# A change to a kernel

A Trainium2 kernel in Tile for eight cores. Each change is traced through the code before it is run; then its result is given, and at the end why.

## The inputs

From the reference program:

~~~python
D_MODEL = 1024
BATCH = 1
SEQ = 2048
DEPTH = 1
N_META = 16
D_MIX = D_MODEL
D_CONV = D_MIX // 2
CONV_WIDTH = 31
GLA_HEADS = 4
GLA_DV = (D_MIX - D_CONV) // GLA_HEADS
GLA_DK = GLA_DV // 2
GLA_GATE_RANK = 16
GLA_TAU = 16.0
CHUNK = 64
D_FF = 4 * D_MODEL
LN_EPS = 1e-5
DEEPNORM_ALPHA = (2.0 * DEPTH) ** 0.25
DEEPNORM_BETA = (8.0 * DEPTH) ** -0.25
SPLIT_SIZES = (D_CONV, D_CONV,
               GLA_HEADS * GLA_DK, GLA_HEADS * GLA_DK,
               GLA_HEADS * GLA_DV, GLA_HEADS * GLA_DV,
               GLA_GATE_RANK)
D_IN = sum(SPLIT_SIZES)
SPLIT_IDX = tuple(int(i) for i in np.cumsum(SPLIT_SIZES)[:-1])
kernel_name = "hymba_conformer_gla_deepnorm"
_first_inputs = setup_float32
_narrow_inputs = setup_float32
~~~

The reference program's inputs, by name, type and shape, before any split over the cores:

~~~text
x: bfloat16 [1, 2048, 1024]
meta_tokens: bfloat16 [16, 1024]
ln_in_g: bfloat16 [1024]
ln_in_b: bfloat16 [1024]
w_in: bfloat16 [1, 1024, 2576]
conv_w: bfloat16 [1, 31, 512]
conv_b: bfloat16 [1, 512]
conv_ln_g: bfloat16 [1, 512]
conv_ln_b: bfloat16 [1, 512]
gate_up: bfloat16 [1, 16, 256]
gate_bias: bfloat16 [1, 256]
gla_norm_g: bfloat16 [1, 128]
w_out: bfloat16 [1, 1024, 1024]
ln1_g: bfloat16 [1, 1024]
ln1_b: bfloat16 [1, 1024]
w_ff1: bfloat16 [1, 1024, 4096]
w_ff2: bfloat16 [1, 4096, 1024]
ln2_g: bfloat16 [1, 1024]
ln2_b: bfloat16 [1, 1024]
~~~

## The kernel

This version passes the check below.

~~~python
import numpy as np
import ml_dtypes
from concourse import mybir, bass
from concourse.libnrt import PhysicalAddress, get_dma_mask_from_physical, logical_to_physical_core_id
F32 = mybir.dt.float32
BF = mybir.dt.bfloat16
U16 = mybir.dt.uint16
AF = mybir.ActivationFunctionType
OP = mybir.AluOpType
ET = mybir.EngineType
ALPHA = 2.0 ** 0.25
EPS = 1e-5
GROUPS = [list(range(8))]
KT = 8
TOK = 256
HALO = 32
NT = TOK + HALO
def input_shard_spec():
    return {}
def _tables():
    ident = np.eye(128, dtype=np.float32)
    s = np.arange(128)[:, None]
    c = np.arange(128)[None, :]
    mask = ((s // 64 == c // 64) & (s <= c)).astype(np.float32)
    stack = (np.arange(128)[:, None] % 32 == np.arange(32)[None, :]).astype(np.float32)
    consts = np.concatenate([ident, mask, stack], axis=1).astype(ml_dtypes.bfloat16)
    percore = np.zeros((8, 30), np.float32)
    for r in range(8):
        percore[r, 0] = 1.0 if r == 0 else 0.0
        percore[r, 1] = 0.0 if r == 0 else 1.0
        for p in range(2):
            for j in range(7):
                percore[r, 2 + 7 * p + j] = 1.0 if j < r else 0.0
                percore[r, 16 + 7 * p + j] = 0.0 if j < r else 1.0
    selh = np.zeros((8, 48, 32), np.float32)
    for r in range(8):
        for i in range(16):
            selh[r, i, i] = 1.0
            selh[r, 32 + i if r == 0 else 16 + i, 16 + i] = 1.0
    return consts, percore, selh.reshape(384, 32).astype(ml_dtypes.bfloat16)
def kernel(tc, ins, outs):
    nc = tc.nc
    out = outs[0][0]
    consts_np, percore_np, selh_np = _tables()
    consts_d = nc.inline_tensor(consts_np, name="consts_tab")
    percore_d = nc.inline_tensor(percore_np, name="percore_tab")
    selh_d = nc.inline_tensor(selh_np, name="selh_tab")
    pid = nc.partition_id()
    x = ins["x"][0]
    w_in = ins["w_in"][0].rearrange("(k p) c -> p k c", p=128)
    w_out = ins["w_out"][0].rearrange("(k p) c -> p k c", p=128)
    w1 = ins["w_ff1"][0].rearrange("(k p) c -> p k c", p=128)
    w2 = ins["w_ff2"][0].rearrange("(f p) c -> p f c", p=128)
    from contextlib import ExitStack
    with ExitStack() as es:
        P = es.enter_context(tc.tile_pool(name="p", bufs=1))
        W = es.enter_context(tc.tile_pool(name="w", bufs=1))
        T = es.enter_context(tc.tile_pool(name="t", bufs=2))
        E_cm = tc.tile_pool(name="e", bufs=1)
        E = E_cm.__enter__()
        PS = es.enter_context(tc.tile_pool(name="ps", bufs=8, space=bass.MemoryType.PSUM))
        es.enter_context(tc.manual_schedule())
        def ps(shape, dt=F32):
            return PS.tile(shape, dt, tag="ps", name="ps")
        V, A, G, M = nc.vector, nc.scalar, nc.gpsimd, nc.tensor
        xt = [E.tile([128, 1024], BF, name=f"x{t}", tag=("vt", "yb")[t]) for t in range(2)]
        xh = E.tile([48, 1024], BF, name="xh", tag="xh_osq")
        consts = P.tile([128, 288], BF, name="consts")
        pc = P.tile([128, 30], F32, name="pc")
        vrow = E.tile([18, 128], BF, name="vrow")
        cw = E.tile([32, 512], BF, name="cw")
        gup = E.tile([128, 256], BF, name="gup")
        vrowb = E.tile([32, 128], BF, name="vrowb")
        warm = P.tile([128, 512], BF, name="warm")
        selh = E.tile([48, 32], BF, name="selh")
        nhalf = P.tile([128, 1], F32, name="nhalf")
        G.memset(nhalf[:], -0.5)
        row = lambda ap: ap.rearrange("(r f) -> r f", f=128)
        for t in range(2):
            for q, eng in ((0, nc.sync), (1, nc.scalar)):
                eng.dma_start(xt[t][:, q * 512:(q + 1) * 512], x[bass.ds(pid * TOK + t * 128, 128), q * 512:(q + 1) * 512])
        hoff = (pid * TOK + 2048 - 32) % 2048
        nc.sync.dma_start(xh[0:32, :], x[bass.ds(hoff, 32), :])
        nc.scalar.dma_start(consts[:], consts_d[:, :])
        nc.sync.dma_start(xh[32:48, :], ins["meta_tokens"][:, :])
        nc.scalar.dma_start(vrow[0:8, :], row(ins["ln_in_g"]))
        nc.sync.dma_start(vrow[8:16, :], row(ins["ln_in_b"]))
        G.dma_start(vrow[16:18, :], row(ins["gate_bias"][0]))
        G.dma_start(selh[:], selh_d[bass.ds(pid * 48, 48), :])
        G.dma_start(pc[:], percore_d[bass.ds(pid, 1), :].partition_broadcast(128))
        V.memset(cw[:], 0.0)
        G.dma_start(cw[0:31, :], ins["conv_w"][0])
        G.memset(warm[:], 1.0)
        V.memset(gup[:], 0.0)
        voff = {"ln_in_g": 0, "ln_in_b": 8, "gate_bias": 16, "conv_b": 18, "conv_ln_g": 22, "conv_ln_b": 26, "gla_norm_g": 30, "ln1_g": 31, "ln1_b": 39}
        nvec = 29
        wg = W.tile([128, 8, 32], BF, name="wg")
        V.memset(wg[:], 0.0)
        wk = W.tile([128, 8, 256], BF, name="wk")
        wv = W.tile([128, 8, 512], BF, name="wv", tag="w8", bufs=6)
        wcv = W.tile([128, 8, 512], BF, name="wcv", tag="w8", bufs=6)
        wcg = W.tile([128, 8, 512], BF, name="wcg", tag="w8", bufs=6)
        wq = W.tile([128, 8, 256], BF, name="wq")
        wr = W.tile([128, 8, 512], BF, name="wr", tag="w8", bufs=6)
        nc.sync.dma_start(wv[:, 0:4], w_in[:, 0:4, 1536:2048])
        nc.sync.dma_start(wv[:, 4:8], w_in[:, 4:8, 1536:2048])
        nc.sync.dma_start(wg[:, :, 0:16], w_in[:, :, 2560:2576])
        nc.sync.dma_start(wk[:], w_in[:, :, 1280:1536])
        nc.sync.dma_start(wcg[:], w_in[:, :, 512:1024])
        nc.sync.dma_start(vrowb[0:4, :], row(ins["conv_b"][0]))
        nc.sync.dma_start(wcv[:], w_in[:, :, 0:512])
        nc.sync.dma_start(vrowb[4:8, :], row(ins["conv_ln_g"][0]))
        nc.sync.dma_start(vrowb[8:12, :], row(ins["conv_ln_b"][0]))
        nc.sync.dma_start(vrowb[12:13, :], row(ins["gla_norm_g"][0]))
        nc.sync.dma_start(vrowb[13:21, :], row(ins["ln1_g"][0]))
        nc.sync.dma_start(vrowb[21:29, :], row(ins["ln1_b"][0]))
        nc.sync.dma_start(wq[:], w_in[:, :, 1024:1280])
        nc.sync.dma_start(wr[:], w_in[:, :, 2048:2560])
        wo = [W.tile([128, 4, 1024], BF, name=f"wo{i}", tag="w8", bufs=6) for i in range(2)]
        for i in range(2):
            nc.sync.dma_start(wo[i][:], w_out[:, 4 * i:4 * i + 4, :])
        ident = consts[:, 0:128]
        stack = consts[:, 256:288]
        amask = consts[:, 128:256].bitcast(U16)
        epst = P.tile([128, 1], F32, name="epst")
        A.activation(epst[:], nhalf[:], AF.Softplus)
        rst = E.tile([128, NT], F32, name="rst")
        V.memset(rst[:], 1.0)
        for c in (0, 16, 32, 96, 160, 224):
            V.memset(rst[:, c:c + 1], 0.0)
        AT = [E.tile([128, 4, 128], BF, name=f"AT{h}") for h in range(2)]
        for h in range(2):
            V.memset(AT[h][:], 0.0)
        ones1 = E.tile([128, 128], BF, name="ones1")
        V.memset(ones1[:], 1.0)
        onesc = E.tile([128, 128], BF, name="onesc")
        V.memset(onesc[:], 1.0 / 512)
        onese = E.tile([128, 32], BF, name="onese")
        G.memset(onese[:], 1.0 / 128)
        kdm4 = E.tile([128, 2, 4, 32], BF, name="kdm4")
        G.memset(kdm4[:], 0.0)
        gsc = E.tile([128, 2, 7], F32, name="gsc")
        G.memset(gsc[:], 0.0)
        gini = E.tile([128, 2, 7], F32, name="gini")
        G.memset(gini[:], 0.0)
        G.memset(gini[:, :, 0:1], 1.0)
        def rstd(ve, n, w=1):
            rs = T.tile([128, w], F32, name=f"rs{w}", bufs=4)
            G.tensor_tensor(out=rs[:n], in0=ve, in1=nhalf[:n].to_broadcast([n, w]), op=OP.pow)
            return rs
        def ln_stats(srcs, n):
            st = T.tile([128, 2, 6], F32, name="st", bufs=4)
            for i, s_ in enumerate(srcs):
                V.bn_stats(st[:n, i, :], s_)
            mv = T.tile([128, 2], F32, name="mv", bufs=4)
            V.bn_aggr(mv[:n], st[:n])
            ve = T.tile([128, 1], F32, name="ve", bufs=4)
            V.tensor_scalar(out=ve[:n], in0=mv[:n, 1:2], scalar1=EPS, scalar2=None, op0=OP.add)
            return mv, rstd(ve[:n], n)
        pwarm = ps([128, 512])
        for _ in range(5):
            M.matmul(pwarm[:], lhsT=warm[:, 0:128], rhs=warm[:], start=True, stop=True)
        sT = E.tile([128, 8, NT], BF, name="sT")
        xn = [E.tile([128, 1024], BF, name=f"xn{t}", tag=f"xn{t}") for t in range(2)]
        xnh = E.tile([48, 1024], BF, name="xnh", tag="xnh_co")
        vec = P.tile([128, 48], F32, name="vec")
        ngb = P.tile([128, 2], F32, name="ngb")
        def vcol(n, i):
            return vec[:, voff[n] + i:voff[n] + i + 1]
        hsum = T.tile([48, 1], F32, name="hsum")
        hmu = T.tile([48, 1], F32, name="hmu")
        hsq = T.tile([48, 1], F32, name="hsq")
        A.activation(xnh[:], xh[:], AF.Copy, accum_out=hsum[:])
        A.activation(hmu[:], hsum[:], AF.Copy, scale=-1.0 / 1024)
        mv0, rs0 = ln_stats([xt[0][:, 0:512], xt[0][:, 512:1024]], 128)
        nb0 = T.tile([128, 1], F32, name="nb")
        st1 = T.tile([128, 2, 6], F32, name="st", bufs=4)
        V.bn_stats(st1[:, 0, :], xt[1][:, 0:512])
        V.tensor_scalar(out=nb0[:], in0=mv0[:, 0:1], scalar1=rs0[:], scalar2=-1.0, op0=OP.mult, op1=OP.mult)
        V.tensor_scalar(out=xn[0][:, 0:512], in0=xt[0][:, 0:512], scalar1=mv0[:, 0:1], scalar2=rs0[:], op0=OP.subtract, op1=OP.mult)
        A.activation(xn[0][:, 512:1024], xt[0][:, 512:1024], AF.Identity, bias=nb0[:], scale=rs0[:])
        V.bn_stats(st1[:, 1, :], xt[1][:, 512:1024])
        A.activation(xnh[:], xh[:], AF.Square, bias=hmu[:], accum_out=hsq[:])
        mv1 = T.tile([128, 2], F32, name="mv", bufs=4)
        V.bn_aggr(mv1[:], st1[:])
        ve1 = T.tile([128, 1], F32, name="ve", bufs=4)
        V.tensor_scalar(out=ve1[:], in0=mv1[:, 1:2], scalar1=EPS, scalar2=None, op0=OP.add)
        rs1 = rstd(ve1[:], 128)
        pv = ps([128, 18], BF)
        M.transpose(pv[:], vrow[:], ident[:18, :18])
        V.tensor_copy(vec[:, 0:18], pv[:])
        V.tensor_scalar(out=ngb[:], in0=vec[:, 16:18], scalar1=-1.0, scalar2=None, op0=OP.mult)
        V.tensor_scalar(out=xn[1][:], in0=xt[1][:], scalar1=mv1[:, 0:1], scalar2=rs1[:], op0=OP.subtract, op1=OP.mult)
        hve = T.tile([48, 1], F32, name="hve")
        V.tensor_scalar(out=hve[:], in0=hsq[:], scalar1=1.0 / 1024, scalar2=EPS, op0=OP.mult, op1=OP.add)
        rsh = rstd(hve[:], 48)
        cwr = E.tile([32, 16, 4, 32], BF, name="cwr", tag="cwr")
        for g in range(4):
            G.dma_start(gup[32 * g:32 * g + 16, :], ins["gate_up"][0])
        G.tensor_copy(cwr[:], cw[:].rearrange("q (g c) -> q g c", c=32).unsqueeze(2).to_broadcast([32, 16, 4, 32]))
        def tr_mm(xsrc):
            pts = []
            for q4 in range(2):
                pt = ps([128, 4, 128], BF)
                pts.append(pt)
                for j in range(4):
                    k = 4 * q4 + j
                    M.transpose(pt[:, j, :], xsrc[:, k * 128:(k + 1) * 128], ident)
            return pts
        def evac(pts, g, b, dstf):
            for j in range(4):
                A.activation(dstf(j), pts[0][:, j, :], AF.Identity, bias=vcol(b, j), scale=vcol(g, j))
                V.tensor_scalar(out=dstf(4 + j), in0=pts[1][:, j, :], scalar1=vcol(g, 4 + j), scalar2=vcol(b, 4 + j), op0=OP.mult, op1=OP.add)
        def tr_evac(xsrc, t, g, b, dstf):
            evac(tr_mm(xsrc), g, b, dstf)
        def keep_warm(n):
            for _ in range(n):
                M.matmul(pwarm[:], lhsT=warm[:, 0:128], rhs=warm[:], start=True, stop=True)
        vt = E.tile([128, 2, 512], BF, name="vt", tag="vt")
        vm = E.tile([128, 512], BF, name="vm")
        KO = (0, 4, 1, 5, 2, 6, 3, 7)
        def vproj(p_, t, ks):
            for i in ks:
                k = KO[i]
                M.matmul(p_[:], lhsT=sT[:, k, HALO + t * 128:HALO + (t + 1) * 128], rhs=wv[:, k, :], start=(i == 0), stop=(i == KT - 1))
        pts0 = tr_mm(xn[0])
        evac(pts0, "ln_in_g", "ln_in_b", lambda k: sT[:, k, HALO:HALO + 128])
        keep_warm(2)
        pv0 = ps([128, 512])
        pv1 = ps([128, 512])
        vproj(pv0, 0, range(0, 2))
        pts1 = tr_mm(xn[1])
        evac(pts1, "ln_in_g", "ln_in_b", lambda k: sT[:, k, HALO + 128:NT])
        V.tensor_scalar(out=xnh[:], in0=xh[:], scalar1=hmu[:], scalar2=rsh[:48], op0=OP.add, op1=OP.mult)
        vproj(pv0, 0, range(2, 8))
        vproj(pv1, 1, range(0, 4))
        pth = ps([128, 8, 32])
        for k in range(8):
            M.matmul(pth[:, k, :], lhsT=xnh[:, k * 128:(k + 1) * 128], rhs=selh[:], start=True, stop=True)
        vproj(pv1, 1, range(4, 8))
        hT = E.tile([128, 8, 32], BF, name="hT")
        V.tensor_tensor(out=hT[:], in0=pth[:], in1=vec[:, 0:8].unsqueeze(2).to_broadcast([128, 8, 32]), op=OP.mult)
        V.tensor_tensor(out=sT[:, :, 0:HALO], in0=hT[:], in1=vec[:, 8:16].unsqueeze(2).to_broadcast([128, 8, 32]), op=OP.add)
        A.activation(vt[:, 0, :], pv0[:], AF.Copy)
        sTa = E.tile([128, 8, TOK], BF, name="sTa")
        V.tensor_scalar(out=sTa[:], in0=sT[:, :, HALO:NT], scalar1=ALPHA, scalar2=None, op0=OP.mult)
        def proj(w, c0, m, lo, hi):
            p_ = ps([128, hi - lo])
            for k in range(KT):
                M.matmul(p_[:m, :], lhsT=w[:, k, c0:c0 + m], rhs=sT[:, k, lo:hi], start=(k == 0), stop=(k == KT - 1))
            return p_
        pg = ps([128, NT])
        for k in range(KT):
            g = k % 4
            M.matmul(pg[32 * g:32 * g + 32, :], lhsT=wg[:, k, :], rhs=sT[:, k, 0:NT], start=(k < 4), stop=(k >= 4), tile_position=(0, 32 * g))
        pwt = ps([128, 16, 32])
        for c in range(16):
            M.matmul(pwt[:, c, :], lhsT=cwr[:, c].rearrange("q j c -> q (j c)"), rhs=ident[:32, :32], start=True, stop=True)
        wt4 = E.tile([128, 16, 8], BF, name="wt4")
        for j in range(4):
            A.activation(wt4[32 * j:32 * j + 32], pwt[32 * j:32 * j + 32, :, j::4], AF.Copy)
        dg = E.tile([128, 16, 8, 32], BF, name="dg", tag="dg")
        for ct in range(4):
            G.tensor_tensor(out=dg[:, 4 * ct:4 * ct + 4], in0=wt4[:, 4 * ct:4 * ct + 4].unsqueeze(3).to_broadcast([128, 4, 8, 32]),
                            in1=stack.unsqueeze(1).unsqueeze(1).to_broadcast([128, 4, 8, 32]), op=OP.mult)
        gd = E.tile([128, NT], BF, name="gd")
        V.tensor_copy(gd[:], pg[:])
        A.activation(vt[:, 1, :], pv1[:], AF.Copy)
        pk = [proj(wk, 0, 128, 0, NT)]
        eb = E.tile([128, 2, NT], F32, name="eb")
        ke = E.tile([128, 2, NT], BF, name="ke")
        bcs = E.tile([128, 2, NT], F32, name="bcs")
        kd = E.tile([128, 2, TOK], BF, name="kd")
        sps = []
        for p in range(2):
            pz = ps([128, NT])
            M.matmul(pz[:], lhsT=gup[:, p * 128:(p + 1) * 128], rhs=gd[:], start=True, stop=True)
            sp = E.tile([128, NT], F32, name="sp", bufs=2)
            A.activation(sp[:], pz[:], AF.Softplus, bias=ngb[:, p:p + 1], scale=-1.0)
            sps.append(sp)
        A.activation(epst[:], nhalf[:], AF.Exp)
        pk.append(proj(wk, 128, 128, 0, NT))
        for p in range(2):
            V.tensor_tensor_scan(bcs[:, p, :], rst[:], sps[p][:], 0.0, OP.mult, OP.add)
        enb = [E.tile([128, NT], F32, name="enb", bufs=2) for _ in range(2)]
        for p in range(2):
            A.activation(enb[p][:], bcs[:, p, :], AF.Exp, scale=1.0 / 16)
            A.activation(eb[:, p, :], bcs[:, p, :], AF.Exp, scale=-1.0 / 16)
        for p in range(2):
            V.tensor_tensor(out=ke[:, p, :], in0=pk[p][:], in1=enb[p][:], op=OP.mult)
            for n in range(4):
                e = HALO + 64 * (n + 1)
                V.tensor_scalar(out=kd[:, p, 64 * n:64 * (n + 1)], in0=ke[:, p, e - 64:e], scalar1=eb[:, p, e - 1:e], scalar2=None, op0=OP.mult)
            V.tensor_scalar(out=kdm4[:, p, :, 16:32], in0=ke[:, p, 16:32].unsqueeze(1).to_broadcast([128, 4, 16]),
                            scalar1=eb[:, p, 31:32], scalar2=pc[:, 0:1], op0=OP.mult, op1=OP.mult)
        pvm = ps([128, 512])
        for k in range(KT):
            g = k % 4
            M.matmul(pvm[32 * g:32 * g + 32, :], lhsT=sT[:, k, 0:32], rhs=wv[:, k, :], start=(k < 4), stop=(k >= 4), tile_position=(0, 32 * g))
        A.activation(vm[:], pvm[:], AF.Copy)
        hc = E.tile([128, 4, NT + 2], BF, name="hc")
        V.memset(hc[:, :, NT:NT + 2], 0.0)
        def conv_in(ct):
            pgt = proj(wcg, ct * 128, 128, 0, NT)
            th = E.tile([128, NT], BF, name="th", bufs=2)
            A.activation(th[:], pgt[:], AF.Tanh, scale=0.5)
            pvl = proj(wcv, ct * 128, 128, 0, NT)
            tv = E.tile([128, NT], BF, name="tv", bufs=2)
            A.activation(tv[:], pvl[:], AF.Copy, scale=0.5)
            return th, tv
        def conv_gate(ct, thv):
            th, tv = thv
            V.scalar_tensor_tensor(out=hc[:, ct, 0:NT], in0=th[:], scalar=1.0, in1=tv[:], op0=OP.add, op1=OP.mult)
            V.tensor_scalar(out=hc[:, ct, 0:16], in0=hc[:, ct, 0:16], scalar1=pc[:, 1:2], scalar2=None, op0=OP.mult)
        kdt = E.tile([128, 2, 2, 128], BF, name="kdt")
        kdmt = E.tile([128, 2, 128], BF, name="kdmt")
        Pn = E.tile([128, 5, 2], F32, name="Pn")
        V.memset(Pn[:, 0, :], 1.0)
        thv0 = conv_in(0)
        ptk = ps([128, 2, 3, 128], BF)
        for p in range(2):
            for t in range(2):
                M.transpose(ptk[:, p, t, :], kd[:, p, t * 128:(t + 1) * 128], ident)
            M.transpose(ptk[:, p, 2, :], kdm4[:, p].rearrange("q a b -> q (a b)"), ident)
        V.tensor_copy(kdmt[:], ptk[:, :, 2, :])
        for p in range(2):
            V.tensor_copy(kdt[:, p], ptk[:, p, 0:2, :])
        conv_gate(0, thv0)
        thv1 = conv_in(1)
        dsm = ps([128, 2, 128])
        for p in range(2):
            for hh in range(2):
                h = 2 * p + hh
                M.matmul(dsm[64 * hh:64 * hh + 64, p, :], lhsT=kdmt[:, p, 64 * hh:64 * hh + 64], rhs=vm[:, h * 128:(h + 1) * 128], start=True, stop=True)
        dsp = [ps([128, 2, 2, 128]) for _ in range(2)]
        for t in range(2):
            for p in range(2):
                for hf in range(2):
                    for hh in range(2):
                        h = 2 * p + hh
                        M.matmul(dsp[hf][64 * hh:64 * hh + 64, t, p, :], lhsT=kdt[64 * hf:64 * hf + 64, p, t, 64 * hh:64 * hh + 64],
                                 rhs=vt[64 * hf:64 * hf + 64, t, h * 128:(h + 1) * 128], start=True, stop=True)
        for n in range(4):
            e = HALO + 64 * (n + 1)
            V.tensor_tensor(out=Pn[:, n + 1, :], in0=Pn[:, n, :], in1=eb[:, :, e - 1], op=OP.mult)
        Sl = E.tile([128, 4, 2, 128], F32, name="Sl")
        pay = E.tile([128, 260], U16, name="pay")
        allp = E.tile([128, 8, 260], U16, name="allp")
        V.tensor_copy(Sl[:, 0], dsm[:])
        conv_gate(1, thv1)
        for n in range(4):
            e = HALO + 64 * (n + 1)
            for p in range(2):
                dst = Sl[:, n + 1, p, :] if n < 3 else pay[:, p * 128:(p + 1) * 128].bitcast(BF)
                V.scalar_tensor_tensor(out=dst, in0=Sl[:, n, p, :], scalar=eb[:, p, e - 1:e], in1=dsp[n % 2][:, n // 2, p, :], op0=OP.mult, op1=OP.add)
        V.tensor_copy(pay[:, 256:260].bitcast(F32), Pn[:, 4, :])
        with tc.collective(replica_groups=GROUPS, shared_outs=[allp[:]], sems=1) as cc:
            inc = cc.remote_dma_broadcast_einops(allp[:], pay[:], remote_sem=cc.sems[0], repeat="R p f -> S p R f")
            cc.wait_inc(cc.sems[0], inc, acquire=[allp[:]])
        gate_d = P.tile([1, 8], U16, name="gate_d")
        nc.sync.dma_start(gate_d[:], allp[0:1, 0, 0:8])
        w1t = []
        for i in range(3):
            t_ = W.tile([128, 8, 1024], BF, name=f"w1_{i}", tag="w16", bufs=3)
            for q in range(2):
                nc.sync.dma_start(t_[:, 4 * q:4 * q + 4, :], w1[:, 4 * q:4 * q + 4, i * 1024:(i + 1) * 1024])
            w1t.append(t_)
        yb = E.tile([128, 4, TOK], BF, name="yb", tag="yb")
        NQ = 284
        def conv_rep(ct):
            hc4 = E.tile([128, 4, NQ], BF, name="hc4", bufs=4)
            for i in range(4):
                pb = ps([128, NQ])
                for j in range(4):
                    M.matmul(pb[32 * j:32 * j + 32, :], lhsT=ident[32 * i:32 * i + 32, 32 * i:32 * i + 32], rhs=hc[32 * i:32 * i + 32, ct, 2 + j:2 + j + NQ],
                             start=True, stop=True, tile_position=(32 * i, 32 * j))
                if i % 2:
                    A.activation(hc4[:, i, :], pb[:], AF.Copy)
                else:
                    V.tensor_copy(hc4[:, i, :], pb[:])
            return hc4
        def conv_mm(ct, hc4):
            py = ps([128, TOK])
            for m in range(8):
                for i in range(4):
                    M.matmul(py[32 * i:32 * i + 32, :], lhsT=dg[:, 4 * ct + i, m, :], rhs=hc4[:, i, 4 * m:4 * m + TOK], start=(m == 0), stop=(m == 7), tile_position=(0, 32 * i))
            A.activation(yb[:, ct, :], py[:], AF.Identity, bias=vcol("conv_b", ct))
        h4 = [None] * 4
        h4[0] = conv_rep(0)
        thv2 = conv_in(2)
        h4[1] = conv_rep(1)
        conv_gate(2, thv2)
        pvb = ps([128, 32], BF)
        M.transpose(pvb[:, :nvec], vrowb[:nvec, :], ident[:nvec, :nvec])
        V.tensor_copy(vec[:, 18:18 + nvec], pvb[:, :nvec])
        thv3 = conv_in(3)
        h4[2] = conv_rep(2)
        conv_gate(3, thv3)
        A.activation(epst[:], nhalf[:], AF.Silu)
        qe = E.tile([128, 2, TOK], BF, name="qe")
        def qproj(p):
            pq = proj(wq, p * 128, 128, HALO, NT)
            V.scalar_tensor_tensor(out=qe[:, p, :], in0=pq[:], scalar=0.125, in1=eb[:, p, HALO:NT], op0=OP.mult, op1=OP.mult)
        qproj(0)
        h4[3] = conv_rep(3)
        qproj(1)
        def scores(hh):
            pa = ps([128, 4, 128])
            for t in range(2):
                for p in range(2):
                    M.matmul(pa[:, 2 * t + p, :], lhsT=ke[64 * hh:64 * hh + 64, p, HALO + t * 128:HALO + (t + 1) * 128],
                             rhs=qe[64 * hh:64 * hh + 64, p, t * 128:(t + 1) * 128], start=True, stop=True)
            V.copy_predicated(AT[hh][:], amask.unsqueeze(1).to_broadcast([128, 4, 128]), pa[:])
        allD = allp[:, 0:7, 256:260].bitcast(F32).rearrange("q j p -> q p j")
        Dm = E.tile([128, 2, 7], F32, name="Dm")
        mj = pc[:, 2:16].rearrange("q (p j) -> q p j", p=2)
        V.tensor_tensor(out=Dm[:], in0=allD, in1=mj, op=OP.mult)
        V.tensor_tensor(out=Dm[:], in0=Dm[:], in1=pc[:, 16:30].rearrange("q (p j) -> q p j", p=2), op=OP.add)
        V.tensor_copy(gsc[:, :, 1:7], Dm[:, :, 6:0:-1])
        wj = E.tile([128, 2, 7], F32, name="wj")
        V.tensor_tensor_scan(wj[:].rearrange("q p j -> q (p j)"), gsc[:].rearrange("q p j -> q (p j)"), gini[:].rearrange("q p j -> q (p j)"), 0.0, OP.mult, OP.add)
        V.tensor_tensor(out=wj[:], in0=wj[:], in1=mj[:, :, ::-1], op=OP.mult)
        wdg = E.tile([128, 2, 7, 128], BF, name="wdg", tag="cwr")
        for j in range(7):
            V.tensor_scalar(out=wdg[:, 0, j, :], in0=ident, scalar1=wj[:, 0, 6 - j:7 - j], scalar2=None, op0=OP.mult)
            if j < 3:
                V.tensor_scalar(out=wdg[:, 1, j, :], in0=ident, scalar1=wj[:, 1, 6 - j:7 - j], scalar2=None, op0=OP.mult)
            else:
                A.activation(wdg[:, 1, j, :], ident, AF.Copy, scale=wj[:, 1, 6 - j:7 - j])
        conv_mm(0, h4[0])
        conv_mm(1, h4[1])
        conv_mm(2, h4[2])
        conv_mm(3, h4[3])
        qg = E.tile([128, 2, TOK], BF, name="qg")
        for p in range(2):
            G.tensor_tensor(out=qg[:, p].rearrange("q (n c) -> q n c", n=4), in0=qe[:, p].rearrange("q (n c) -> q n c", n=4),
                            in1=Pn[:, 0:4, p].unsqueeze(2).to_broadcast([128, 4, 64]), op=OP.mult)
        Slb = E.tile([128, 4, 2, 128], BF, name="Slb")
        G.tensor_copy(Slb[:], Sl[:])
        sr = E.tile([128, 4, TOK], BF, name="sr")
        def rproj(h):
            pr = proj(wr, h * 128, 128, HALO, NT)
            A.activation(sr[:, h, :], pr[:], AF.Silu)
        rproj(0)
        pmean = ps([128, TOK])
        for ct in range(4):
            M.matmul(pmean[:], lhsT=onesc[:], rhs=yb[:, ct, :], start=(ct == 0), stop=(ct == 3))
        yc = E.tile([128, 4, TOK], BF, name="yc", tag="xn0")
        ysq = E.tile([128, 4, TOK], BF, name="ysq", tag="xn1")
        for ct in range(4):
            V.tensor_tensor(out=yc[:, ct, :], in0=yb[:, ct, :], in1=pmean[:], op=OP.subtract)
            A.activation(ysq[:, ct, :], yc[:, ct, :], AF.Square)
        pS = ps([128, 2, 128])
        for p in range(2):
            for j in range(7):
                M.matmul(pS[:, p, :], lhsT=wdg[:, p, j, :], rhs=allp[:, j, p * 128:(p + 1) * 128].bitcast(BF), start=(j == 0), stop=(j == 6))
        Sinb = E.tile([128, 2, 128], BF, name="Sinb")
        A.activation(Sinb[:], pS[:], AF.Copy)
        scores(0)
        scores(1)
        rproj(1)
        pvr = ps([128, 2])
        for t in range(2):
            for ct in range(4):
                M.matmul(pvr[:, t:t + 1], lhsT=ysq[:, ct, t * 128:(t + 1) * 128], rhs=onesc[:, 0:1], start=(t == 0 and ct == 0), stop=(ct == 3), skip_group_check=True)
        crs = E.tile([128, 2], F32, name="crs")
        V.tensor_scalar(out=crs[:], in0=pvr[:], scalar1=EPS, scalar2=None, op0=OP.add)
        crp = rstd(crs[:], 128, 2)
        cdg = E.tile([128, 2, 128], BF, name="cdg")
        for t in range(2):
            V.tensor_scalar(out=cdg[:, t, :], in0=ident, scalar1=crp[:, t:t + 1], scalar2=None, op0=OP.mult)
        osq = E.tile([128, 2, 4, 128], BF, name="osq", tag="xh_osq")
        og = E.tile([128, 2, 4, 128], F32, name="og", tag="dg")
        go = E.tile([128, 2, 4, 128], BF, name="go")
        def attn_mm(t):
            po = [ps([128, 2, 128]) for _ in range(2)]
            for hh in range(2):
                for p in range(2):
                    M.matmul(po[hh][:, p, :], lhsT=vt[:, t, (2 * p + hh) * 128:(2 * p + hh + 1) * 128], rhs=AT[hh][:, 2 * t + p, :],
                             start=(p == 0), stop=False, skip_group_check=True)
            for c in range(2):
                n = 2 * t + c
                for p in range(2):
                    for hh in range(2):
                        M.matmul(po[hh][:, p, c * 64:(c + 1) * 64], lhsT=Slb[64 * hh:64 * hh + 64, n, p, :], rhs=qe[64 * hh:64 * hh + 64, p, n * 64:(n + 1) * 64],
                                 start=False, stop=False, skip_group_check=True)
            for p in range(2):
                for hh in range(2):
                    M.matmul(po[hh][:, p, :], lhsT=Sinb[64 * hh:64 * hh + 64, p, :], rhs=qg[64 * hh:64 * hh + 64, p, t * 128:(t + 1) * 128],
                             start=False, stop=True, skip_group_check=True)
            return po
        def attn_sq(t, po):
            for hh in range(2):
                A.activation(osq[:, t, 2 * hh:2 * hh + 2, :], po[hh][:], AF.Square)
        def attn_og(t, po):
            for hh in range(2):
                V.scalar_tensor_tensor(out=og[:, t, 2 * hh:2 * hh + 2, :], in0=po[hh][:], scalar=vcol("gla_norm_g", 0),
                                       in1=sr[:].rearrange("q (p h) c -> q h p c", h=2)[:, hh, :, t * 128:(t + 1) * 128], op0=OP.mult, op1=OP.mult)
        def rms_mm(t):
            pss = ps([128, 4])
            for c in range(4):
                M.matmul(pss[:, c:c + 1], lhsT=osq[:, t, c, :], rhs=onese[:, 0:1], start=True, stop=True, skip_group_check=True)
            return pss
        def rms_pow(pss):
            gve = T.tile([128, 4], F32, name="gve")
            V.tensor_scalar(out=gve[:], in0=pss[:], scalar1=EPS, scalar2=None, op0=OP.add)
            return rstd(gve[:], 128, 4)
        def rms_dg(grs):
            gdg = T.tile([128, 4, 128], BF, name="gdg")
            for c in range(4):
                V.tensor_scalar(out=gdg[:, c, :], in0=ident, scalar1=grs[:, c:c + 1], scalar2=None, op0=OP.mult)
            return gdg
        def gout(t, gdg):
            pb = ps([128, 4, 128])
            M.matmul(pb[:], lhsT=ones1[:], rhs=gdg[:], start=True, stop=True)
            V.tensor_tensor(out=go[:, t], in0=og[:, t], in1=pb[:], op=OP.mult)
        def residual(pm, src, t):
            for k in range(KT):
                M.matmul(pm[k // 4][:, (k % 4) * 128:(k % 4 + 1) * 128], lhsT=src[:, k, t * 128:(t + 1) * 128], rhs=ident,
                         start=(k % 4 == 0), stop=False, skip_group_check=True)
        def mix0(t):
            r_ = [ps([128, 512]) for _ in range(2)]
            residual(r_, sTa, t)
            return r_
        def mix1(t):
            for k in range(4):
                for hf in range(2):
                    M.matmul(pm[t][hf][:], lhsT=co[:, k, t * 128:(t + 1) * 128], rhs=wo[0][:, k, hf * 512:(hf + 1) * 512], start=False, stop=False, skip_group_check=True)
        def mix2(t):
            for hf in range(2):
                for k in range(4):
                    M.matmul(pm[t][hf][:], lhsT=go[:, t, 2 * (k % 2) + k // 2, :], rhs=wo[1][:, k, hf * 512:(hf + 1) * 512], start=False, stop=(k == 3), skip_group_check=True)
        s1T = P.tile([128, 8, TOK], BF, name="s1T")
        def ln1(t):
            mv, rs = ln_stats([pm[t][0][:], pm[t][1][:]], 128)
            nb = T.tile([128, 1], F32, name="nb")
            V.tensor_scalar(out=nb[:], in0=mv[:, 0:1], scalar1=rs[:], scalar2=-1.0, op0=OP.mult, op1=OP.mult)
            sn = T.tile([128, 1024], BF, name="sn")
            V.tensor_scalar(out=sn[:, 0:512], in0=pm[t][0][:], scalar1=mv[:, 0:1], scalar2=rs[:], op0=OP.subtract, op1=OP.mult)
            A.activation(sn[:, 512:1024], pm[t][1][:], AF.Identity, bias=nb[:], scale=rs[:])
            return sn
        po0 = attn_mm(0)
        attn_sq(0, po0)
        rproj(2)
        pcr = ps([128, TOK])
        for t in range(2):
            M.matmul(pcr[:, t * 128:(t + 1) * 128], lhsT=ones1[:], rhs=cdg[:, t, :], start=True, stop=True)
        pss0 = rms_mm(0)
        grs0 = rms_pow(pss0)
        co = E.tile([128, 4, TOK], BF, name="co", tag="xnh_co")
        def conv_out(ct):
            V.tensor_tensor(out=yc[:, ct, :], in0=yc[:, ct, :], in1=pcr[:], op=OP.mult)
            A.activation(co[:, ct, :], yc[:, ct, :], AF.Silu, bias=vcol("conv_ln_b", ct), scale=vcol("conv_ln_g", ct))
        po1 = attn_mm(1)
        conv_out(0)
        attn_sq(1, po1)
        conv_out(1)
        rproj(3)
        conv_out(2)
        gdg0 = rms_dg(grs0)
        pss1 = rms_mm(1)
        pm = [mix0(0)]
        grs1 = rms_pow(pss1)
        attn_og(0, po0)
        conv_out(3)
        gout(0, gdg0)
        attn_og(1, po1)
        gdg1 = rms_dg(grs1)
        pm.append(mix0(1))
        mix1(0)
        mix2(0)
        gout(1, gdg1)
        mix1(1)
        sn0 = ln1(0)
        mix2(1)
        tr_evac(sn0, 0, "ln1_g", "ln1_b", lambda k: s1T[:, k, 0:128])
        sn1 = ln1(1)
        E_cm.__exit__(None, None, None)
        F = es.enter_context(tc.tile_pool(name="f", bufs=1, reuse_waits="tile"))
        w1_3 = F.tile([128, 8, 1024], BF, name="w1_3")
        for q in range(2):
            nc.sync.dma_start(w1_3[:, 4 * q:4 * q + 4, :], w1[:, 4 * q:4 * q + 4, 3072:4096])
        w1t.append(w1_3)
        w2t = []
        for i in range(6):
            t_ = W.tile([128, 4, 1024], BF, name=f"w2_{i}", tag="w8", bufs=6)
            nc.sync.dma_start(t_[:], w2[:, 4 * i:4 * i + 4, :])
            w2t.append(t_)
        for i in range(6, 8):
            t_ = F.tile([128, 4, 1024], BF, name=f"w2_{i}")
            nc.sync.dma_start(t_[:], w2[:, 4 * i:4 * i + 4, :])
            w2t.append(t_)
        g2b = F.tile([128, 1024], BF, name="g2b")
        b2b = F.tile([128, 1024], BF, name="b2b")
        nc.sync.dma_start(g2b[:], ins["ln2_g"][0:1, :].partition_broadcast(128))
        nc.sync.dma_start(b2b[:], ins["ln2_b"][0:1, :].partition_broadcast(128))
        hf_ = F.tile([128, 32, TOK], BF, name="hff")
        s1Ta = F.tile([128, 8, TOK], BF, name="s1Ta")
        def ff1(m, lo, hi):
            p_ = ps([128, hi - lo])
            for k in range(KT):
                M.matmul(p_[:], lhsT=w1t[m // 8][:, k, (m % 8) * 128:(m % 8 + 1) * 128], rhs=s1T[:, k, lo:hi], start=(k == 0), stop=(k == KT - 1))
            r = T.tile([128, TOK], BF, name="rl", bufs=3)
            A.activation(r[:, :hi - lo], p_[:], AF.Relu)
            return r
        def ffsq(m, lo, hi, r):
            V.tensor_tensor(out=hf_[:, m, lo:hi], in0=r[:, :hi - lo], in1=r[:, :hi - lo], op=OP.mult)
        PRE = 10
        for m in range(6):
            ffsq(m, 0, 128, ff1(m, 0, 128))
        tr_evac(sn1, 1, "ln1_g", "ln1_b", lambda k: s1T[:, k, 128:256])
        for m in range(6, PRE):
            ffsq(m, 0, 128, ff1(m, 0, 128))
        for m in range(PRE):
            ffsq(m, 128, 256, ff1(m, 128, 256))
        V.tensor_scalar(out=s1Ta[:], in0=s1T[:], scalar1=ALPHA, scalar2=None, op0=OP.mult)
        for m in range(PRE, 32):
            ffsq(m, 0, 256, ff1(m, 0, 256))
        yt = [F.tile([128, 1024], BF, name=f"y{t}") for t in range(2)]
        gat = [W.tile([128, 7, 1024], BF, name=f"gat{t}", tag="w16", bufs=3) for t in range(2)]
        oview = out.rearrange("(r t p) d -> t p r d", p=128, t=2)
        HV = [slice(0, 512), slice(512, 1024)]
        def ff2(t):
            pf = [ps([128, 512]) for _ in range(2)]
            residual(pf, s1Ta, t)
            for hf in range(2):
                for f in range(32):
                    M.matmul(pf[hf][:], lhsT=hf_[:, f, t * 128:(t + 1) * 128], rhs=w2t[f // 4][:, f % 4, HV[hf]], start=False, stop=(f == 31), skip_group_check=True)
            mv, rs = ln_stats([pf[0][:], pf[1][:]], 128)
            yn = F.tile([128, 512], F32, name="yn", bufs=1)
            V.scalar_tensor_tensor(out=yn[:, HV[0]], in0=pf[0][:], scalar=mv[:, 0:1], in1=g2b[:, HV[0]], op0=OP.subtract, op1=OP.mult)
            nb = T.tile([128, 1], F32, name="nb")
            V.tensor_scalar(out=nb[:], in0=mv[:, 0:1], scalar1=rs[:], scalar2=-1.0, op0=OP.mult, op1=OP.mult)
            y2 = F.tile([128, 512], BF, name="y2", bufs=1)
            A.activation(y2[:], pf[1][:], AF.Identity, bias=nb[:], scale=rs[:])
            V.scalar_tensor_tensor(out=yt[t][:, HV[0]], in0=yn[:, HV[0]], scalar=rs[:], in1=b2b[:, HV[0]], op0=OP.mult, op1=OP.add)
            V.tensor_tensor(out=y2[:], in0=y2[:], in1=g2b[:, HV[1]], op=OP.mult)
            V.tensor_tensor(out=yt[t][:, HV[1]], in0=y2[:], in1=b2b[:, HV[1]], op=OP.add)
        with tc.collective(replica_groups=GROUPS, shared_outs=[gat[0][:], gat[1][:]], sems=4) as cc:
            for t in range(2):
                ff2(t)
                for arm in tc.SwitchCoreId([ET.Pool, ET.SP], n=128):
                    rank = arm.logical % 8
                    dst = logical_to_physical_core_id(arm.logical - rank, arm.node_id_4, trn_type="TRN2")
                    if rank == 0:
                        tot = 0
                        for r in range(1, 8):
                            src = logical_to_physical_core_id(arm.logical + r, arm.node_id_4, trn_type="TRN2")
                            tot += bin(get_dma_mask_from_physical(src, dst)).count("1")
                        if t == 0:
                            cc.wait_entry_barrier(synchronizes=[gat[0][:], gat[1][:]])
                        nc.sync.dma_start(oview[t, :, 0, :], yt[t][:])
                        for hf in range(2):
                            cc.wait_inc(cc.sems[2 * t + hf], tot, acquire=[gat[t][:, :, HV[hf]]])
                            nc.sync.dma_start(oview[t, :, 1:, HV[hf]], gat[t][:, :, HV[hf]])
                    else:
                        mask = get_dma_mask_from_physical(arm.pa.phys, dst)
                        pa_ = PhysicalAddress.from_phys(dst, node_id=arm.node_id_4)
                        for hf in range(2):
                            cc.remote_dma(gat[t][:, rank - 1, HV[hf]], yt[t][:, HV[hf]], remote_sem=cc.sems[2 * t + hf], pid=pa_.pnc, routing_id=pa_.rid, dma_engine_mask=mask)
~~~

## The check

Each version is built for the chip and then run in the instruction-level simulator with its race detector on. The run must end, and the outputs must be finite and agree with the reference within bounds. A version can fail by a data race, a semaphore race, a deadlock, NaN or inf, wrong values, a read of memory that it has not written, or a refusal by the build. The simulator fills memory that was never written with NaN and refuses most reads of bytes that still belong to an earlier tile. Tile gives a tile its slot at its first write; tiles of one tag take their slots in the order in which the code first writes them, while other ready work may be reordered; a deadlock over slots is found when the kernel is built.

## Change 1, to the kernel above

~~~diff
--- before.py
+++ after.py
@@ -23,7 +23,8 @@
     c = np.arange(128)[None, :]
     mask = ((s // 64 == c // 64) & (s <= c)).astype(np.float32)
     stack = (np.arange(128)[:, None] % 32 == np.arange(32)[None, :]).astype(np.float32)
-    consts = np.concatenate([ident, mask, stack], axis=1).astype(ml_dtypes.bfloat16)
+    rep16 = (np.arange(128)[None, :] % 32 == np.arange(128)[:, None]).astype(np.float32)
+    consts = np.concatenate([ident, mask, stack, rep16], axis=1).astype(ml_dtypes.bfloat16)
     percore = np.zeros((8, 30), np.float32)
     for r in range(8):
         percore[r, 0] = 1.0 if r == 0 else 0.0
@@ -65,7 +66,7 @@
         V, A, G, M = nc.vector, nc.scalar, nc.gpsimd, nc.tensor
         xt = [E.tile([128, 1024], BF, name=f"x{t}", tag=("vt", "yb")[t]) for t in range(2)]
         xh = E.tile([48, 1024], BF, name="xh", tag="xh_osq")
-        consts = P.tile([128, 288], BF, name="consts")
+        consts = P.tile([128, 416], BF, name="consts")
         pc = P.tile([128, 30], F32, name="pc")
         vrow = E.tile([18, 128], BF, name="vrow")
         cw = E.tile([32, 512], BF, name="cw")
@@ -89,9 +90,9 @@
         G.dma_start(selh[:], selh_d[bass.ds(pid * 48, 48), :])
         G.dma_start(pc[:], percore_d[bass.ds(pid, 1), :].partition_broadcast(128))
         V.memset(cw[:], 0.0)
+        gup16 = E.tile([16, 256], BF, name="gup16")
+        G.dma_start(gup16[:], ins["gate_up"][0])
         G.dma_start(cw[0:31, :], ins["conv_w"][0])
-        G.memset(warm[:], 1.0)
-        V.memset(gup[:], 0.0)
         voff = {"ln_in_g": 0, "ln_in_b": 8, "gate_bias": 16, "conv_b": 18, "conv_ln_g": 22, "conv_ln_b": 26, "gla_norm_g": 30, "ln1_g": 31, "ln1_b": 39}
         nvec = 29
         wg = W.tile([128, 8, 32], BF, name="wg")
@@ -135,15 +136,7 @@
         V.memset(ones1[:], 1.0)
         onesc = E.tile([128, 128], BF, name="onesc")
         V.memset(onesc[:], 1.0 / 512)
-        onese = E.tile([128, 32], BF, name="onese")
-        G.memset(onese[:], 1.0 / 128)
-        kdm4 = E.tile([128, 2, 4, 32], BF, name="kdm4")
-        G.memset(kdm4[:], 0.0)
-        gsc = E.tile([128, 2, 7], F32, name="gsc")
-        G.memset(gsc[:], 0.0)
-        gini = E.tile([128, 2, 7], F32, name="gini")
-        G.memset(gini[:], 0.0)
-        G.memset(gini[:, :, 0:1], 1.0)
+        V.memset(warm[:], 1.0)
         def rstd(ve, n, w=1):
             rs = T.tile([128, w], F32, name=f"rs{w}", bufs=4)
             G.tensor_tensor(out=rs[:n], in0=ve, in1=nhalf[:n].to_broadcast([n, w]), op=OP.pow)
@@ -173,12 +166,9 @@
         A.activation(xnh[:], xh[:], AF.Copy, accum_out=hsum[:])
         A.activation(hmu[:], hsum[:], AF.Copy, scale=-1.0 / 1024)
         mv0, rs0 = ln_stats([xt[0][:, 0:512], xt[0][:, 512:1024]], 128)
-        nb0 = T.tile([128, 1], F32, name="nb")
         st1 = T.tile([128, 2, 6], F32, name="st", bufs=4)
         V.bn_stats(st1[:, 0, :], xt[1][:, 0:512])
-        V.tensor_scalar(out=nb0[:], in0=mv0[:, 0:1], scalar1=rs0[:], scalar2=-1.0, op0=OP.mult, op1=OP.mult)
-        V.tensor_scalar(out=xn[0][:, 0:512], in0=xt[0][:, 0:512], scalar1=mv0[:, 0:1], scalar2=rs0[:], op0=OP.subtract, op1=OP.mult)
-        A.activation(xn[0][:, 512:1024], xt[0][:, 512:1024], AF.Identity, bias=nb0[:], scale=rs0[:])
+        V.tensor_scalar(out=xn[0][:], in0=xt[0][:], scalar1=mv0[:, 0:1], scalar2=rs0[:], op0=OP.subtract, op1=OP.mult)
         V.bn_stats(st1[:, 1, :], xt[1][:, 512:1024])
         A.activation(xnh[:], xh[:], AF.Square, bias=hmu[:], accum_out=hsq[:])
         mv1 = T.tile([128, 2], F32, name="mv", bufs=4)
@@ -195,8 +185,15 @@
         V.tensor_scalar(out=hve[:], in0=hsq[:], scalar1=1.0 / 1024, scalar2=EPS, op0=OP.mult, op1=OP.add)
         rsh = rstd(hve[:], 48)
         cwr = E.tile([32, 16, 4, 32], BF, name="cwr", tag="cwr")
-        for g in range(4):
-            G.dma_start(gup[32 * g:32 * g + 16, :], ins["gate_up"][0])
+        onese = E.tile([128, 32], BF, name="onese")
+        G.memset(onese[:], 1.0 / 128)
+        kdm4 = E.tile([128, 2, 4, 32], BF, name="kdm4")
+        G.memset(kdm4[:], 0.0)
+        gsc = E.tile([128, 2, 7], F32, name="gsc")
+        G.memset(gsc[:], 0.0)
+        gini = E.tile([128, 2, 7], F32, name="gini")
+        G.memset(gini[:], 0.0)
+        G.memset(gini[:, :, 0:1], 1.0)
         G.tensor_copy(cwr[:], cw[:].rearrange("q (g c) -> q g c", c=32).unsqueeze(2).to_broadcast([32, 16, 4, 32]))
         def tr_mm(xsrc):
             pts = []
@@ -212,7 +209,10 @@
                 A.activation(dstf(j), pts[0][:, j, :], AF.Identity, bias=vcol(b, j), scale=vcol(g, j))
                 V.tensor_scalar(out=dstf(4 + j), in0=pts[1][:, j, :], scalar1=vcol(g, 4 + j), scalar2=vcol(b, 4 + j), op0=OP.mult, op1=OP.add)
         def tr_evac(xsrc, t, g, b, dstf):
-            evac(tr_mm(xsrc), g, b, dstf)
+            pts = tr_mm(xsrc)
+            for j in range(4):
+                V.tensor_scalar(out=dstf(j), in0=pts[0][:, j, :], scalar1=vcol(g, j), scalar2=vcol(b, j), op0=OP.mult, op1=OP.add)
+                A.activation(dstf(4 + j), pts[1][:, j, :], AF.Identity, bias=vcol(b, 4 + j), scale=vcol(g, 4 + j))
         def keep_warm(n):
             for _ in range(n):
                 M.matmul(pwarm[:], lhsT=warm[:, 0:128], rhs=warm[:], start=True, stop=True)
@@ -224,6 +224,8 @@
                 k = KO[i]
                 M.matmul(p_[:], lhsT=sT[:, k, HALO + t * 128:HALO + (t + 1) * 128], rhs=wv[:, k, :], start=(i == 0), stop=(i == KT - 1))
         pts0 = tr_mm(xn[0])
+        pgu = ps([128, 256])
+        M.matmul(pgu[:], lhsT=consts[0:16, 288:416], rhs=gup16[:], start=True, stop=True)
         evac(pts0, "ln_in_g", "ln_in_b", lambda k: sT[:, k, HALO:HALO + 128])
         keep_warm(2)
         pv0 = ps([128, 512])
@@ -232,6 +234,7 @@
         pts1 = tr_mm(xn[1])
         evac(pts1, "ln_in_g", "ln_in_b", lambda k: sT[:, k, HALO + 128:NT])
         V.tensor_scalar(out=xnh[:], in0=xh[:], scalar1=hmu[:], scalar2=rsh[:48], op0=OP.add, op1=OP.mult)
+        V.tensor_copy(gup[:], pgu[:])
         vproj(pv0, 0, range(2, 8))
         vproj(pv1, 1, range(0, 4))
         pth = ps([128, 8, 32])
@@ -598,8 +601,9 @@
         s1Ta = F.tile([128, 8, TOK], BF, name="s1Ta")
         def ff1(m, lo, hi):
             p_ = ps([128, hi - lo])
-            for k in range(KT):
-                M.matmul(p_[:], lhsT=w1t[m // 8][:, k, (m % 8) * 128:(m % 8 + 1) * 128], rhs=s1T[:, k, lo:hi], start=(k == 0), stop=(k == KT - 1))
+            for i in range(KT):
+                k = KO[i] if m == 0 else i
+                M.matmul(p_[:], lhsT=w1t[m // 8][:, k, (m % 8) * 128:(m % 8 + 1) * 128], rhs=s1T[:, k, lo:hi], start=(i == 0), stop=(i == KT - 1))
             r = T.tile([128, TOK], BF, name="rl", bufs=3)
             A.activation(r[:, :hi - lo], p_[:], AF.Relu)
             return r
~~~

### Trace

1. The hunks in order.
 - `_tables`: adds `rep16` [128,128], so the constant table goes from 288 to 416 columns.
 - `consts` tile: 288 to 416 columns in pool `P`.
 - Loads: new `gup16` [16,256] in pool `E`, filled by a DMA on the gpsimd queue. `G.memset(warm)` and `V.memset(gup)` are removed.
 - Setup: the `onese`, `kdm4`, `gsc`, `gini` memsets leave; `V.memset(warm[:], 1.0)` arrives.
 - Layer norm of tile 0: `nb0` and the ScalarE half of `xn[0]` leave; one VectorE instruction writes all 1024 columns.
 - After `cwr`: the four `gup` DMAs leave; the moved GpSimd memsets arrive.
 - `tr_evac`: inlined, with the engines of the two halves swapped.
 - New PSUM tile `pgu` (tag `ps`) with one matmul, and later `V.tensor_copy(gup[:], pgu[:])`.
 - `ff1`: k order `KO` when `m == 0`.

2. Does `rep16` rebuild the old `gup`? The expression is `arange(128)[None, :] % 32 == arange(128)[:, None]`, so row r, column c is 1 where c % 32 = r. The matmul takes `lhsT=consts[0:16, 288:416]`, which is K=16 by M=128, and `rhs=gup16[:]`, which is K=16 by N=256. Output row c is the sum over r of rep16[r,c]·gup16[r].
 - c=0 gives gup16[0], and c=15 gives gup16[15].
 - c=16 needs r=16, which is outside the slice, so it gives 0.
 - c=37 gives gup16[5], and c=127 (remainder 31) gives 0.

 The old code put `gate_up` in rows 32g to 32g+15 and zeros elsewhere. Each sum has at most one nonzero product, with factor 1, and the rounding back to bf16 is exact. The contents are equal.

3. Do the column offsets hold? ident is 0:128, mask 128:256, stack 256:288, and rep16 288:416. The slices `ident`, `stack` and `amask` keep their places. `consts_d` is [128,416], as is the tile, and the scalar-queue DMA moves all of it. Closed.

4. Is every byte of `gup` written before it is read? The removed memset zeroed rows that the DMAs did not touch. The copy now covers [128,256] from `pgu`, and `start=True` on the single matmul overwrites all 128 partitions by 256 columns. The reader is `lhsT=gup[:, p * 128:(p + 1) * 128]` in the `pz` loop, later in the code. `gup16` has 16 rows and its DMA fills all of them. Nothing is left unwritten.

5. Are the operands of the new instructions legal? The `pgu` output is 256 fp32, 1 KiB, inside one 2 KiB bank, with both operands bf16 in SBUF at partition 0. The copy runs on VectorE with a PSUM input and an SBUF output, which the Trainium skill's PSUM page allows; GpSimd, which has no PSUM access, is not used.

6. Could the extra `ps` tile lock up the eight slots? First writes run: `pwarm` 1, `pv` 2, `pts0` 3 and 4, `pgu` 5, `pv0` 6, `pts1` 7 and 8. `pv1` is called early but first written by `vproj(pv1, 1, range(0, 4))`, so it is ninth.
 - It can take `pwarm`'s slot, whose last matmul is in `keep_warm(2)`, already earlier on the PE.
 - `pth` is tenth and can take `pv`'s slot, whose reader `V.tensor_copy(vec[:, 0:18], pv[:])` comes early.
 - `pg` and `pwt` can follow into the slots of `pts0`, freed by the first `evac`.

 `pgu` itself is freed by the VectorE copy, which stands ahead of `hT` and waits only for earlier work. A later middle case such as `po0` or `pm` sees the same tiles before it as previously, since `pgu` is long dead. No cycle.

7. Can the PE hang at the `pgu` matmul? It needs the `gup16` and `consts` DMAs. On the gpsimd queue, `gup16` follows the `pc` load and precedes the `cw` load, which waits for a VectorE memset having no input. Neither load depends on the PE. The VectorE copy sits after the `xnh` write, which needs `rsh`, a GpSimd power of `hve`; `hve` needs only earlier VectorE and ScalarE work. That chain ends.

8. Is `warm` written before the warmup matmuls? `V.memset(warm[:], 1.0)` stands before `def rstd`, and `pwarm`'s matmuls come after the `ln_stats` definition. The write is first, under the same name, over all 512 columns.

9. Do the moved memsets still precede their readers and partial writers? `kdm4` is zeroed after `cwr` is declared; `V.tensor_scalar(out=kdm4[:, p, :, 16:32], ...)` comes after the gate. `gsc` and `gini` feed the scan after the collective. `onese` feeds `rms_mm`. `gini[:, :, 0:1]` is set to 1 after its own zeroing on the same engine, and Tile records that overlap. All hold.

10. Does removing `nb0` change values? The ScalarE half was x·rs − mean·rs; the VectorE form is (x − mean)·rs on the whole row, equal up to rounding. `nb` is still allocated in `ln1` and `ff2` with two buffers.

11. Does the `tr_evac` swap misplace a scale? VectorE has mult by `vcol(g, j)` and add of `vcol(b, j)`; ScalarE for 4+j has `scale=vcol(g, 4 + j)` and `bias=vcol(b, 4 + j)`. Source `pts[0]` belongs to VectorE and `pts[1]` to ScalarE, two different PSUM tiles and so different banks; no bank is shared between the engines.

12. Does `KO` break accumulation in `ff1`? KO = (0,4,1,5,2,6,3,7) visits each k once. `start=(i == 0)` falls on k=0 and `stop=(i == 7)` on k=7. For other m, k=i. Sums are complete for lo:hi = 0:128 and 128:256.

13. Is there SBUF for 256 B of `consts` and 512 B of `gup16`? Bytes per partition, each tile padded to 32: `P` 6400; `W` 107008 (49152 for `w8`, 49152 for `w16`, 8704 for the rest); `T` 8960; `E` 87584, with `gup16` included. The sum is 209952. The Trainium skill's SBUF page gives about 208 KiB usable, so about 2,900 bytes remain. Pool `F` opens after `E` closes and needs about 63 KiB, less than `E`.

14. Weighing: the riskiest new access is the `gup` read in `pz`, now dependent on one matmul and one copy. The full-width write `V.tensor_copy(gup[:], pgu[:])` closes it. The slimmest margin is the SBUF total, which fits by about 2,900 bytes. No fault was found, so a pass is the forecast.

Verdict before the run: it passes the check (chance of passing: 92 in 100).

### Result

The version passed the check.

## Why change 1 passed

A near version read memory that it had not written, or went out of bounds:

~~~text
concourse.bass_interp.WorkerFailure: Worker process crashed during simulation: 1 (exit code 1), 2 (exit code 1), 3 (exit code 1), 4 (exit code 1), 5 (exit code 1), 6 (exit code 1), 7 (exit code 1), 8 (exit code 1)
Worker 1 raised ValueError: gup_125: access pattern [[8192, 4], [1, 4096]] at element offset 0, with 2-byte elements, spans bytes [0, 8192) of each partition, counted from the tensor's first byte there, but the tensor's bytes there are [0, 512). On trn2 a run past the end does not wrap into the next partition: it lands on whatever is allocated after the tensor in the same one. Keep the access inside the tensor, or allocate one tensor that covers the whole range
[cut]
~~~

From that version to this one (the hunks that bear on the fault; one other is left out):

~~~diff
--- before.py
+++ after.py
@@ -24,5 +24,6 @@
     mask = ((s // 64 == c // 64) & (s <= c)).astype(np.float32)
     stack = (np.arange(128)[:, None] % 32 == np.arange(32)[None, :]).astype(np.float32)
-    consts = np.concatenate([ident, mask, stack], axis=1).astype(ml_dtypes.bfloat16)
+    rep16 = (np.arange(128)[None, :] % 32 == np.arange(128)[:, None]).astype(np.float32)
+    consts = np.concatenate([ident, mask, stack, rep16], axis=1).astype(ml_dtypes.bfloat16)
     percore = np.zeros((8, 30), np.float32)
     for r in range(8):
@@ -90,6 +91,6 @@
         G.dma_start(pc[:], percore_d[bass.ds(pid, 1), :].partition_broadcast(128))
         V.memset(cw[:], 0.0)
-        V.memset(gup[:], 0.0)
-        G.dma_start(gup[:].rearrange("(g r) c -> g r c", r=32)[:, 0:16, :], ins["gate_up"][0].unsqueeze(0).to_broadcast([4, 16, 256]))
+        gup16 = E.tile([16, 256], BF, name="gup16")
+        G.dma_start(gup16[:], ins["gate_up"][0])
         G.dma_start(cw[0:31, :], ins["conv_w"][0])
         voff = {"ln_in_g": 0, "ln_in_b": 8, "gate_bias": 16, "conv_b": 18, "conv_ln_g": 22, "conv_ln_b": 26, "gla_norm_g": 30, "ln1_g": 31, "ln1_b": 39}
@@ -224,4 +225,6 @@
                 M.matmul(p_[:], lhsT=sT[:, k, HALO + t * 128:HALO + (t + 1) * 128], rhs=wv[:, k, :], start=(i == 0), stop=(i == KT - 1))
         pts0 = tr_mm(xn[0])
+        pgu = ps([128, 256])
+        M.matmul(pgu[:], lhsT=consts[0:16, 288:416], rhs=gup16[:], start=True, stop=True)
         evac(pts0, "ln_in_g", "ln_in_b", lambda k: sT[:, k, HALO:HALO + 128])
         keep_warm(2)
@@ -232,4 +235,5 @@
         evac(pts1, "ln_in_g", "ln_in_b", lambda k: sT[:, k, HALO + 128:NT])
         V.tensor_scalar(out=xnh[:], in0=xh[:], scalar1=hmu[:], scalar2=rsh[:48], op0=OP.add, op1=OP.mult)
+        V.tensor_copy(gup[:], pgu[:])
         vproj(pv0, 0, range(2, 8))
         vproj(pv1, 1, range(0, 4))
~~~

The kernel uses the 16 rows of `gate_up` starting at each of partitions 0, 32, 64 and 96 of `gup`, zeros elsewhere. That replication could most easily have broken, and it broke in the near version. There one DMA wrote `gup[:].rearrange("(g r) c -> g r c", r=32)[:, 0:16, :]`. In that view the row dim r comes after g and steps whole partitions.

The message shows the result: pattern `[[8192, 4], [1, 4096]]`. The 8192 is 32 rows of 256 elements. The 16 rows of 256 fold into one run of 4096 elements, 8192 bytes, in each of four partitions, while `gup` holds 512 there.

The deciding rule, in the Trainium skill's DMA page, is that an SBUF-side DMA pattern takes its partition from dim 0 only; later dims run along the same partition. The message gives the consequence: a run past the tensor's end does not wrap into the next partition.

The passing version lands `gate_up` in `gup16`, 16 partitions of 512 bytes, with the partition in dim 0. The matmul `lhsT=consts[0:16, 288:416]` spreads it: column c of `rep16` is 1 at row c % 32, so c=37 takes row 5 and c=16 takes nothing. `V.tensor_copy(gup[:], pgu[:])` writes all 128 partitions, zeros included, before `pz` reads them. The kernel before the change was protected by four DMAs, each to the plain slice `gup[32 * g:32 * g + 16, :]`.

On a chip. No chip run of this version is shown, and a pass in the simulator leaves that open.

The trace in hindsight. The forecast was right. Steps 2 and 4 decided it: the one-hot product equals the old `gup`, and the full-width copy writes every byte before `pz` reads it. Recounted, the sums stand: 6400 + 107008 + 8960 + 87584 = 209952, leaving about 2,900 of about 212,800; `F` needs 64512 bytes, 63 KiB. The PSUM order, with `pgu` fifth and `pv1` ninth, also holds. The pass settles the doubts of steps 6, 7 and 13 over slots, the `pgu` wait and space. The trace did not consider a single-DMA replication, the form that failed in the near version.

To carry over. When a change replicates rows across SBUF partition groups, check that every DMA pattern on the SBUF side steps partitions in dim 0 alone. If a matmul does the replication instead, check its selector row by row, and that the evacuation covers all partitions, zeros included.
